# A change to a kernel

A Trainium2 kernel in raw Bass. Each change is traced through the code before it is run; then its result is given, and at the end why.

## The inputs

From the reference program:

~~~python
D_MODEL = 1024
BATCH = 1
SEQ = 512
DEPTH = 1
GRID_W = 64
CTX_LEN = 256
N_HEADS = 8
N_KV_HEADS = 2
HEAD_DIM = 64
WINDOW = 128
BLOCK = 128
ROPE_BASE = 10000.0
M_HEADS = 4
M_DIM = 128
CHUNK = 128
CONV_W = 3
ATT_WIDTH = N_HEADS * HEAD_DIM
KV_WIDTH = N_KV_HEADS * HEAD_DIM
M_WIDTH = M_HEADS * M_DIM
MIX_WIDTH = ATT_WIDTH + M_WIDTH
IN_SPLITS = (ATT_WIDTH, KV_WIDTH, KV_WIDTH, M_WIDTH, M_WIDTH, M_WIDTH, M_WIDTH, 4 * M_HEADS)
IN_COLS = sum(IN_SPLITS)
N_EXPERTS = 16
EXPERT_FF = 512
CAPACITY = 2
EPS = 1e-6
NEG = -1e30
f32 = jnp.float32
DEPTH_2 = 2
A_HEADS = 8
IDX_HEADS = 4
IDX_DIM = 64
TOPK_MAX = 256
B_HEADS = 4
B_VDIM = 2 * HEAD_DIM
D_A = A_HEADS * HEAD_DIM
D_B = B_HEADS * B_VDIM
FFN_HIDDEN = -(-8 * D_MODEL // (3 * 256)) * 256
ROPE_THETA = 10000.0
DENSE_Q_BLOCK = 128
SPARSE_Q_BLOCK = 32
POS_OFFSET_MAX = 4096
D_IN = sum(IN_WIDTHS)
_drawn_inputs = setup_inputs
def setup_inputs(seed=0):
    out = dict(first_inputs(seed))
    for name, value in second_inputs(seed + 1).items():
        if name != "x":
            out[name + "_2"] = value
    return out
def setup_inputs(seed=0):
    import zlib
    import numpy as np
    out = dict(_drawn_inputs(seed))
    spreads = {}
    factors = {'norm1_w': 6.505,
     'norm2_w': 5.445,
     'q_norm_w': 8.0,
     'k_norm_w': 8.0,
     'sink': 8.0,
     'mlstm_norm_w': 5.97,
     'a_q_norm_2': 8.0,
     'a_k_norm_2': 8.0,
     'idx_k_norm_2': 5.566,
     'b_q_norm_2': 5.604,
     'b_k_norm_2': 6.222,
     'b_subln_2': 12.657,
     'ffn_norm_2': 2.829}
    for name, (base, spread) in spreads.items():
        noise = np.random.default_rng([zlib.crc32(name.encode()), seed]).standard_normal(out[name].shape)
        drawn = base * np.exp(spread * noise) if base else spread * noise
        out[name] = __import__('jax').numpy.asarray(drawn.astype(out[name].dtype))
    for name, factor in factors.items():
        out[name] = (out[name] * factor).astype(out[name].dtype)
    return out
~~~

## The kernel

This version passes the check below. Parts that the changes do not touch are left out, as marked.

~~~python
import numpy as np
import concourse.bass as bass
from concourse import mybir
from contextlib import ExitStack
F32 = mybir.dt.float32
F32R = mybir.dt.float32r
I32 = mybir.dt.int32
ALU = mybir.AluOpType
ACT = mybir.ActivationFunctionType
X = mybir.AxisListType.X
NEG = -1e30
EPS = 1e-6
# ... lines 13 to 47 left out
class Nothing:
    def op(self, *args, **kw):
# ... lines 50 to 56 stand in the diff
    def up(self, ins, *events):
        self.n += 1
        ins.then_inc(self.sem, 1)
        for e in events:
            if self.counted:
                assert self.at[e] >= self.n, e
            else:
                self.at[e] = self.n
        return (self.sem, self.n)
    def __getitem__(self, event):
        return (self.sem, self.at[event] if self.counted else self.at.get(event, 0))
# ... lines 68 to 75 left out
class Queue:
    def __init__(self, e):
        self.e, self.met = e, {}
    def wait_ge(self, sem, value):
        if self.met.get(sem.name, 0) < value:
            self.e.wait_ge(sem, value)
            self.met[sem.name] = value
class Banks:
    def __init__(self, T, first=0, n=8, shared=None):
        self.T, self.i, self.first, self.n = T, 0, first, n
        self.held, self.emptied = (shared.held, shared.emptied) if shared else (set(), [[] for _ in range(8)])
    def one(self):
        b = self.i % self.n
        while self.first + b in self.held:
            b = (b + 1) % self.n
        self.i = b + 1
        self.held.add(self.first + b)
        return self.first + b
# ... lines 94 to 100 left out
    def clear(self, *banks):
        for b in banks:
            for signal, event in self.emptied[b]:
                self.T.wait_ge(*signal[event])
    def give(self, b, *events):
        self.held.discard(b)
        self.emptied[b] = events
# ... lines 108 to 110 left out
def body(nc, d, out, ctx):
    def sb(name, shape, dt=F32):
        return ctx.enter_context(nc.sbuf_tensor(name, shape, dt))
    def sem(name):
        return ctx.enter_context(nc.semaphore(name))
    PS = ctx.enter_context(nc.psum_tensor("PS", [128, 4096], F32))
    def ps(b, n=512, m=128):
        return PS[0:m, 512 * b:512 * b + n]
    kept = CST["tokens"][0]
    cst = sb("cst", [128, kept])
    def C(name, a=0, b=None, p=128, p0=0):
        o, w = CST[name]
        return cst[p0:p, o + a:o + (w if b is None else b)]
    ident = C("ident")
    XT = sb("XT", [128, 8, 512])
# ... lines 126 to 131 left out
    sb("halves", [128, 8192])
    OPH = nc.alloc_sbuf_tensor_at("OPH", [128, 8, 512], F32R, offset=hx)
    OPL = nc.alloc_sbuf_tensor_at("OPL", [128, 8, 512], F32R, offset=hx + 16384)
# ... lines 135 to 141 stand in the diff
    RC2 = sb("RC2", [128, 4, 64])
    RS2 = sb("RS2", [128, 4, 64])
    CO = sb("CO", [128, 4, 40])
    AC8 = sb("AC8", [128, 2, 64])
    DN = sb("DN", [128, 2, 16])
    pos = sb("pos", [128, 4], I32)
    NRAW, NHL, NRX = 4, 3, 7
# ... lines 149 to 152 left out
    def mem(name, at, n, dt=F32):
        return nc.alloc_sbuf_tensor_at(name, [128, n], dt, offset=base + 4 * at)
# ... lines 155 to 157 left out
    FM, RX, RT = mem("FM", 0, 10752), mem("RX", 10752, 6144), mem("RT", 16896, 4096, F32R)
    RXS = [RX[:, 1024 * i:1024 * i + 1024] for i in range(6)] + [mem("RX6", 29184, 1024)[:, :]]
    RO, RH = mem("RO", 20992, 4096, F32R), mem("RH", 25088, 4096, F32R)
    MY = mem("MY", 20992, 8192, F32R)
    AL = mem("AL", 6144, 24756)
    MR, MQ = mem("MR", 6144, 8192, F32R), mem("MQ", 26016, 1024)
# ... lines 164 to 169 stand in the diff
        after, gain = None, None
    seq = []
    slot_of = [None] * (NRAW + NRX)
# ... lines 173 to 175 left out
    def plan(w, per, ncols, split, wide=False, pad=None, own=None, pool=False, at=None, place=None):
        first = len(seq)
        for k0 in range(0, w.shape[0] // 128, per):
# ... lines 179 to 213 left out
    def plan_row(w, ncols, pool=False):
        return plan(w, 2 if ncols > 256 else 4, ncols, True, pool=pool)
    def plan_col(w, pool=False):
        return [plan(w[:, n0:n0 + 256], 4, 256, True, pool=pool) for n0 in range(0, w.shape[1], 256)]
    J = {}
# ... lines 219 to 244 left out
    J["mod"] += [mod_rest[0:8], mod_rest[8:16]]
    J["out"] = [[plan(d["w_out"][0][512 * x:512 * x + 512, n0:n0 + 256], 4, 256, True, pool=(x == 0 and n0 < 768))[0]
# ... lines 247 to 277 stand in the diff
        J["upa", l] = plan_col(d["w_up_a_2"][l])
        J["out2", l] = plan_col(d["w_out_2"][l])
# ... lines 280 to 285 left out
    def signal(name):
        signals.append(Signal(sem(name)))
        return signals[-1]
# ... lines 289 to 294 stand in the diff
    scored, weighed = signal("scored"), signal("weighed")
    summed = signal("summed")
    copy_v, copy_a = signal("copy_v"), signal("copy_a")
    copied = Either(copy_v, copy_a)
    set_v, set_a = signal("set_v"), signal("set_a")
    sq, root, rstd = signal("sq"), signal("root"), signal("rstd")
    squares = signal("squares")
    scaled, nhi, nlo = signal("scaled"), signal("nhi"), signal("nlo")
# ... lines 303 to 308 left out
    added = signal("added")
    moe_v, moe_a = signal("moe_v"), signal("moe_a")
# ... lines 311 to 361 left out
    RSTR = SM[:, 356:360]
# ... lines 363 to 369 left out
    AC = SM[:, 300:324].rearrange("p (a k) -> p a k", a=3)
# ... lines 371 to 457 left out
    def programs(T, V, A, G, Y):
        B = Banks(T)
        D = Banks(T, 3, 4, B)
        PB = places
# ... lines 462 to 468 left out
        def act_hi(upto):
            while nxt["hi"] < min(upto, end["hi"]):
                q = seq[nxt["hi"]]
                nxt["hi"] += 1
                if not q.split:
                    continue
                A.wait_ge(wsem[q.slot], q.loaded)
                if q.half_before:
                    A.wait_ge(*prod["w", q.half_before.i])
                if q.pad:
                    A.wait_ge(*zero_p["hi", q.i])
                    h, s = widen(q, q.hi), widen(q, q.raw)
                    if q.gain:
                        A.wait_ge(*set_v["ac", "modB"])
                    for k in range(8):
                        hi.up(A.e.activation(h[:, k], s[:, k], ACT.Copy, scale=q.gain(k) if q.gain else 1.0), ("k", q.i, k),
                              *([("w", q.i)] if k == 7 else []))
                else:
                    hi.up(A.e.activation(q.fhi, q.flat, ACT.Copy), ("w", q.i))
        def dve_lo(upto):
            while nxt["lo_v"] < min(upto, end["lo_v"]):
                q = seq[nxt["lo_v"]]
                nxt["lo_v"] += 1
                if not q.split or q.pool:
                    continue
                if q.pad:
                    V.wait_ge(*zero_p["lo", q.i])
                    h, l, s = widen(q, q.hi), widen(q, q.lo), widen(q, q.raw)
                    for k in range(8):
                        V.wait_ge(*hi["k", q.i, k])
                        ends = [("w", q.i)] if k == 7 else []
                        if q.gain:
                            lo_v.up(V.e.scalar_tensor_tensor(l[:, k], s[:, k], q.gain(k), h[:, k].bitcast(F32),
                                                             ALU.mult, ALU.subtract), *ends)
                        else:
                            lo_v.up(V.e.tensor_tensor(l[:, k], s[:, k], h[:, k].bitcast(F32), ALU.subtract), *ends)
                else:
                    V.wait_ge(*hi["w", q.i])
                    lo_v.up(V.e.tensor_tensor(q.flo, q.flat, q.fhi.bitcast(F32), ALU.subtract), ("w", q.i))
# ... lines 508 to 517 left out
                    zero_p.up(G.e.tensor_copy(q.hi, zero), ("hi", q.i))
# ... lines 519 to 522 left out
        def take(i):
            q = seq[i]
            if q.split:
                T.wait_ge(*hi["w", i])
                T.wait_ge(*lo["w", i])
            else:
                T.wait_ge(wsem[q.slot], q.loaded)
            return q
# ... lines 531 to 534 left out
        def pe_rows(key, pieces, lhs, tiles, ncols, operand, emptied, after, between=lambda n: None):
# ... lines 536 to 556 left out
        def pe_cols(key, columns, rhs, N, operand, emptied, after):
            for c, pieces in enumerate(columns):
                bs = [B.one(), B.one()]
                K = sum(seq[i].kc for i in pieces)
# ... lines 561 to 581 left out
        def pe_sum(st, k, SQ, N):
            if k == 0:
                PB[st] = B.one()
                B.clear(PB[st])
            T.wait_ge(*sq[st, k])
            summed.up(T.e.matmul(ps(PB[st], N), C("ones"), SQ[:, k % SQ.shape[1], 0:N], start=(k == 0), stop=(k == 7)), (st, k))
            if k == 7:
                B.give(PB[st], (root, st))
# ... lines 590 to 597 left out
        def dve_rstd(st, N, R_):
            V.wait_ge(*root[st])
            rstd.up(V.e.reciprocal(R_[:, 0:N], R_[:, 0:N]), st)
        def dve_norm(nm, dst, src, N, by, shift, R_, TMP, between=lambda s: None):
# ... lines 602 to 618 left out
        def act_norm(nm, dst, N, shift, TMP, between=lambda k: None):
# ... lines 620 to 717 left out
                row_v.up(V.e.tensor_copy(o[:, :, 1, :], o[:, :, 0, :]), (r, "rows"))
# ... lines 719 to 721 left out
                row_v.up(V.e.tensor_copy(o[:, 320:384], o[:, 256:320]), (r, "rows"))
# ... lines 723 to 981 left out
        SHIFT = {"x1": lambda k: mod[:, 0, k, 0:1], "c1": lambda k: mod[:, 0, k, 1:2], "x2": lambda k: mod[:, 3, k, 0:1]}
        BY = {"x1": lambda k: AC[:, 0, k:k + 1], "c1": lambda k: AC[:, 1, k:k + 1], "x2": lambda k: AC[:, 2, k:k + 1]}
# ... lines 984 to 1232 left out
        def pe_block_turned(name, src, tidied, ring=B):
# ... lines 1234 to 1245 left out
        def dve_block_split(name, low, high, gain=None):
# ... lines 1247 to 1459 left out
        def rows(dr, ap, a=0, n=1):
# ... lines 1461 to 1516 left out
            step(V.e.tensor_tensor(aarg, mcol, mlast, ALU.subtract), "rows")
# ... lines 1518 to 1529 left out
        HN = in_(AR1, 16776, 1056).rearrange("p (d h e) -> p d h e", d=2, h=4)
# ... lines 1531 to 1606 left out
                    prod.up(T.e.matmul(ps(b2), C("ident", 32 * dr + h, 32 * dr + h + 1, 36).to_broadcast([36, 128]), MM,
                                       start=True, stop=True), ("mb", dr, h))
# ... lines 1609 to 1736 left out
        def dve_cells():
# ... lines 1738 to 1779 left out
            for n in range(11):
                if n < 8:
# ... lines 1782 to 1786 left out
                    hn, dn = HN[:, dr, :, 0:129], DN[:, dr, :]
# ... lines 1788 to 1837 left out
        def raw_halves(k):
            if k < 4:
                return OPH[:, k, :], OPL[:, k, :]
            return RT[:, 1024 * (k - 4):1024 * (k - 4) + 512], RT[:, 1024 * (k - 4) + 512:1024 * (k - 4) + 1024]
        def act_gained(nm, m):
            if nm == "x2":
                nhi.up(A.e.activation(raw_halves(m)[0], XT[:, m, :], ACT.Copy), (nm, m))
            else:
                nhi.up(A.e.activation(OPH[:, m, :], XT[:, m, :], ACT.Copy, scale=vc(nm[0], 8 * nm[1] + m)), (nm, m))
        def dve_gained(nm, m):
            V.wait_ge(*nhi[nm, m])
            if nm == "x2":
                high, low = raw_halves(m)
# ... lines 1851 to 1854 left out
        def act_square_added(key, m, SQ):
            if m >= 2:
                A.wait_ge(*squares[key, m - 1])
            sq.up(A.e.activation(SQ[:, min(m, 1), :], XT[:, m, :], ACT.Square), (key, m))
        def dve_square_added(key, m, SQ):
            if m > 1:
                V.wait_ge(*squares[key, m - 1])
            V.wait_ge(*sq[key, m])
            squares.up(V.e.tensor_tensor(SQ[:, 0, :], SQ[:, 0, :], SQ[:, 1, :], ALU.add), (key, m))
        def pe_sum_added(key, SQ):
            PB[key] = B.one()
            B.clear(PB[key])
            T.wait_ge(*squares[key, 6])
            T.e.matmul(ps(PB[key]), C("ones"), SQ[:, 0, :], start=True, stop=False)
# ... lines 1869 to 1880 left out
        def act_add_cols(key, columns, SQ, stat, nm=None):
            for c, pieces in enumerate(columns):
                for i in pieces:
                    act_hi(i + 3)
                if stat:
                    for m in (2 * c, 2 * c + 1):
                        A.wait_ge(*added[key, m])
# ... lines 1888 to 1892 left out
        def pe_add_cols(key, columns, rhs, operand, SQ, stat, also=lambda m: None):
            def after(m):
# ... lines 1895 to 1906 left out
            mm = mm3(ps(PB["router"]), (q.hi[:, k, :], q.lo[:, k, :]), raw_halves(k), k == 0, k == 7)
# ... lines 1908 to 1910 left out
        def pe_router_bias():
            q = seq[J["router"][0]]
            T.wait_ge(wsem[q.slot], q.loaded)
# ... lines 1914 to 1917 left out
                mm = T.e.matmul(ps(b, 16), SHIFT["x2"](k).to_broadcast([128, 128]), q.raw[:, k, :], start=(k == 0), stop=(k == 7))
# ... lines 1919 to 1937 left out
        def pool_out():
            G.wait_ge(*prod["cell", 7])
            pool_lo(J["router"][0] + 1)
        def summed_up(l):
            return {"x2": "out", 0: "moe", 1: ("ffo", 0, 1)}[l]
        def pe_root_rows(l):
            T.wait_ge(*root[summed_up(l)])
            b = B.one()
            B.clear(b)
            for t in range(4):
                mm = T.e.transpose(ps(b)[:, t:t + 1], RST[0:1, 128 * t:128 * t + 128], ident[0:1, 0:1])
# ... lines 1949 to 1955 stand in the diff
        sm = in_(FM, 8448, 16)
        GC, OF = in_(FM, 8464, 8), in_(FM, 8472, 8)
        AFX = mem("AFX", 8480, 192, F32R)[:, :].rearrange("p (t g a) -> p t g a", t=4, g=8)
        A16 = [in_(FM, 512 * i, 512)[0:16, :] for i in range(2)]
        T16 = in_(FM, 1024, 128)[0:16, :]
# ... lines 1961 to 2064 stand in the diff
        def pe_gate_up(g):
            PB["gu", g] = (B.one(), B.one())
            B.clear(*PB["gu", g])
# ... lines 2068 to 2078 stand in the diff
            B.give(PB["gu", g][1], (moe_v, ("act", g)))
        def pe_act_turned(g):
            T.wait_ge(*moe_v["act", g])
# ... lines 2082 to 2100 left out
        def pe_down(g):
            b = B.two()
# ... lines 2103 to 2117 stand in the diff
            g0, g1 = BACK[part]
            for g in range(g0, g1):
                T.wait_ge(*moe_v["oht", g])
            for m in ms:
                b = B.one()
                B.clear(b)
                for g in range(g0, g1):
                    T.wait_ge(*moe_v["y", g, m // 4])
# ... lines 2126 to 2131 left out
        def pe_moe():
# ... lines 2133 to 2142 left out
            T.wait_ge(*moe_v["aff"])
            b = B.one()
            B.clear(b)
            for t in range(4):
                mm = T.e.transpose(PS[0:16, 512 * b + 128 * t:512 * b + 128 * t + 128], AFF[:, t, :], ident)
# ... lines 2148 to 2155 stand in the diff
            for q in range(4):
                mm = T.e.transpose(ps(b)[:, 16 * q:16 * q + 16], A16[1][:, 128 * q:128 * q + 128], ident[0:16, 0:16])
# ... lines 2158 to 2160 left out
            T.wait_ge(*moe_v["mk"])
# ... lines 2162 to 2164 left out
            for r in range(3):
                mm = T.e.matmul(ps(b, 64)[:, 16 * r + 16:64].rearrange("p (t e) -> p t e", e=16), C("ones"),
                                MK[:, r, :].unsqueeze(1).to_broadcast([128, 3 - r, 16]), start=False, stop=(r == 2))
# ... lines 2168 to 2189 stand in the diff
                    pe_down(s - 1)
                if s < 8:
                    pe_act_turned(s)
            pe_back(4, range(0, 4))
        def pe_moe_last(n):
# ... lines 2195 to 2215 stand in the diff
                    A.wait_ge(*prod["gu", s, 0])
# ... lines 2217 to 2246 stand in the diff
            end["lo_v"] = J["idx", 0][0]
            V.wait_ge(*turned["rows", "x2"])
            V.wait_ge(*rstd.up(V.e.reciprocal(RSTR, ps(PB["rows", "x2"], 4)), ("rows", "x2")))
            V.wait_ge(*prod["router bias"])
# ... lines 2251 to 2255 left out
            step(V.e.tensor_tensor(LG, LG, sm[:, 0:4].unsqueeze(2).to_broadcast([128, 4, 16]), ALU.subtract), "far")
            V.wait_ge(*moe_a["exp"])
# ... lines 2258 to 2266 stand in the diff
                t8 = T16[:, 8 * (r % 2):8 * (r % 2) + 8]
                step(V.e.max(t8, A16[r % 2]))
# ... lines 2269 to 2272 left out
            V.wait_ge(*prod["slot"])
            step(V.e.scalar_tensor_tensor(SL, ps(PB["slot"], 64).rearrange("p (t e) -> p t e", t=4), 1.0, MK, ALU.add, ALU.mult),
                 "slot")
            step(V.e.tensor_scalar(SL, SL, -1.0, None, ALU.add))
            def onehot(x, q):
                moe_v.up(V.e.tensor_tensor(
# ... lines 2279 to 2301 stand in the diff
                    dve_back(back_at[s])
                if s:
                    for n in range(2):
                        high, low = ye(s - 1, n)
                        V.wait_ge(*moe_a["y", s - 1, n])
                        moe_v.up(V.e.scalar_tensor_tensor(low, ps(PB["y", s - 1] + n), GC[:, s - 1:s], high.bitcast(F32),
                                                          ALU.mult, ALU.subtract), ("y", s - 1, n))
# ... lines 2309 to 2320 stand in the diff
        HEADS_BEST = [("head", i, h) for i in (1, 2, 3) for h in range(4)]
        HEADS_BEST += [("best", i, x) for i in (1, 2, 3) for x in range(16)]
# ... lines 2323 to 2325 left out
        def index(l, who):
            for what, i, x in HEADS_BEST:
                n = 128 * (i + 1)
                score = SCO[i - 1]
                if what == "head" and who == "pe":
# ... lines 2331 to 2333 left out
                    for t in range(i + 1):
                        T.wait_ge(*copied[("idx", l), t, "q"])
                        T.wait_ge(*copied[("idx", l), t, "k"])
# ... lines 2337 to 2359 left out
                elif what == "best" and who == "dve":
# ... lines 2361 to 2365 left out
                    V.wait_ge(*idx_v.up(V.e.match_replace(z, t8, a, -3.0e38)))
# ... lines 2367 to 2371 left out
            for _ in range(n):
                next(steps_, None)
# ... lines 2374 to 2380 stand in the diff
            elif n == 1:
                pe_root_rows(1)
# ... lines 2383 to 2407 left out
        def pe_row_tile(q, m, t, b, key, i):
# ... lines 2409 to 2411 left out
            ends = [("w", i)] if t == 3 else []
# ... lines 2413 to 2419 left out
        def act_rows2(l):
# ... lines 2421 to 2423 left out
            for t in range(4):
                p = ps(PB[("idx", l), t], 324)
                A.wait_ge(*prod[("idx", l), t])
# ... lines 2427 to 2432 left out
            for n in ("bq", "bk", "bv"):
                key = (n, l)
                r0_ = rope_no.get((key, 0))
                for m, i in enumerate(J[key]):
                    act_hi(i + 3)
                    if m == 3:
                        for t in range(4):
# ... lines 2440 to 2444 left out
                            elif t % 2:
                                copy_a.up(A.e.activation(row_value(key, t), ps(PB[key, t]), ACT.Copy,
                                                         scale=RSTR[:, t:t + 1]), (key, t))
# ... lines 2448 to 2452 left out
        def dve_rows2(l):
# ... lines 2454 to 2456 left out
            for t in range(4):
                p = ps(PB[("idx", l), t], 324)
                V.wait_ge(*prod[("idx", l), t])
                V.wait_ge(*rstd["rows", l])
                idx_v.up(V.e.tensor_scalar(IW[:, t, :], p[:, 320:324], RSTR[:, t:t + 1], 0.0625, ALU.mult, ALU.mult), ("iw", l, t))
                dve_rope(first + t)
# ... lines 2463 to 2468 stand in the diff
                r0_ = rope_no.get((key, 0))
                dve_table(("aq" if n == "bv" else n) + str(l), RC2[:, :, :], RS2[:, :, :])
# ... lines 2471 to 2535 left out
        def pe_between(l):
# ... lines 2537 to 2554 left out
            for g, pieces in enumerate(J["gate", l]):
                bs = [D.one(), D.one()]
                for n, i in enumerate(pieces):
                    q = take(i)
                    for j in range(2):
# ... lines 2560 to 2566 left out
                        ends = [("w", i)] if j else []
# ... lines 2568 to 2610 left out
        def act_between(l):
            first = rope_no[("aq", l), 0]
            for y in range(UPB0 + 20):
# ... lines 2614 to 2632 left out
                if at:
# ... lines 2634 to 2636 left out
                    mix_a.up(A.e.activation(tile, tile, ACT.Tanh, scale=0.5,
                                            bias=vc("gb", 16 * l + 8 * (g % 2) + 2 * (g // 2) + j)), ("g", l, g, j))
# ... lines 2639 to 2960 left out
        def pe_ffn(l):
            for f, (c0, c1) in enumerate(PARTS):
                for c, both in enumerate(J["ffi", l, f]):
                    bs = [[B.one() for _ in range(2)] for _ in range(2)]
                    for x, pieces in enumerate(both):
                        for n, i in enumerate(pieces):
                            q = take(i)
                            for j in range(2):
# ... lines 2969 to 2975 left out
                                ends = [("w", i)] if j else []
# ... lines 2977 to 3008 left out
        def dve_ffn(l):
            dve_rstd(("out2", l), 512, RST)
            V.wait_ge(*rstd["out2", l])
# ... lines 3012 to 3036 left out
        def pe_result():
            for k in range(8):
                T.wait_ge(*added[("ffo", 1, 1), k])
# ... lines 3040 to 3080 left out
        def vector_engine():
# ... lines 3082 to 3084 left out
            dve_proj1()
            dve_att1()
            dve_cells()
# ... lines 3088 to 3094 stand in the diff
                dve_mix(l)
                dve_ffn(l)
# ... lines 3097 to 3107 left out
        def sync_engine():
            wide = False
            sync_tokens()
            for q in seq:
                if q.i == J["mv"][0]:
                    sync_setup()
                if q.before:
                    p = q.before
                    if p.split:
                        Y.wait_ge(*hi["w", p.i])
                        Y.wait_ge(*lo["w", p.i])
                        if p.gain:
                            Y.wait_ge(*prod["router bias"])
                    else:
# ... lines 3122 to 3129 stand in the diff
                    Y.e.dma_start(TOKENS[:, :], d["cst"][:, kept:]).then_inc(s_tokens, 16)
                Y.e.dma_start(q.raw, q.src.rearrange("(k p) n -> p k n", p=128)).then_inc(wsem[q.slot], 16)
            n = 0
            for t in range(4):
                for f in range(2):
                    Y.wait_ge(*copied["or", t, f])
# ... lines 3136 to 3138 left out
            Y.wait_ge(s_out, n)
# ... lines 3140 to 3169 left out
~~~

## The check

Each version is built for the chip and then run in the instruction-level simulator with its race detector on. The run must end, and the outputs must be finite and agree with the reference within bounds. A version can fail by a data race, a semaphore race, a deadlock, NaN or inf, wrong values, a read of memory that it has not written, or a refusal by the build. The simulator fills memory that was never written with NaN and refuses most reads of bytes that still belong to an earlier tile. The race detector takes semaphore waits and drains, with what follows from them, as order. Queue order serves between TensorE's matmuls and transposes, except in the row-tile case below; on another engine it does not order a compute instruction's write after an earlier compute instruction's read, whatever the distance. It also counts as data races, when nothing orders them, two engines on one PSUM bank and 32-partition quadrant, reads included; two matmuls from different row tiles of one tiling mode into one bank and quadrant; and two Pool instructions in which different Q7 cores both read or both write the same 16 partitions, the cores being counted from each operand's start partition. A wait on an engine's compute instruction covers its earlier compute instructions. Most reads of SBUF or PSUM bytes last written under another tensor's name are refused, padding included.

## Change 1, to the kernel above

~~~diff
--- before.py
+++ after.py
@@ -50,7 +50,7 @@
         return self
     wait_ge = then_inc = dma_start = matmul = transpose = activation = op
     tensor_copy = tensor_tensor = tensor_scalar = scalar_tensor_tensor = tensor_reduce = op
-    tensor_tensor_scan = tensor_tensor_reduce = reciprocal = memset = max = match_replace = op
+    tensor_tensor_scan = tensor_tensor_reduce = reciprocal = memset = max = match_replace = indirect_dma_start = op
 class Signal:
     def __init__(self, sem):
         self.sem, self.n, self.at, self.counted = sem, 0, {}, False
@@ -135,7 +135,8 @@
     XP = nc.alloc_sbuf_tensor_at("XP", [128, 8, 1024], F32, offset=hx)
     RST = sb("RST", [128, 512])
     RB = sb("RB", [128, 1288])
-    RSH = sb("RSH", [128, 8], F32R)
+    IDX = sb("IDX", [128, 8], mybir.dt.uint32)
+    XROWS = nc.dram_tensor("rows_dram", (512, 1024), F32, kind="Internal").ap()
     VT = sb("VT", [128, 256])
     MOD = sb("MOD", [128, 96])
     SM = sb("SM", [128, 512])
@@ -164,6 +165,9 @@
     FF, FR = mem("FF", 6144, 3072), mem("FR", 9216, 20480, F32R)
     ORM = mem("ORM", 6144, 4096)
     TOKENS = mem("TOKENS", 30208, 512)
+    XTOK = mem("XTOK", 25088, 4096)[:, :].rearrange("p (t f) -> p t f", t=4)
+    ONCE = mem("ONCE", 16896, 12288)
+    H3 = mem("H3", 18944, 1296, F32R)
     def in_(t, o, n):
         return t[:, o:o + n]
     class Piece:
@@ -247,31 +251,39 @@
                  for n0 in range(0, 1024, 256)] for x in range(2)]
     J["router"] = plan(d["w_router"][0], 8, 16, True, pad=16, own=(RH[:, 0:1024], RH[:, 1024:2048]))
     seq[J["router"][0]].gain = lambda k: SM[:, 316 + k:317 + k]
-    EXTRA = {NRAW + NRX + j: i for j, i in enumerate((2, 3, 6, 7, 0, 1, 4, 5))}
-    EXTRA.update({2 * (NRAW + NRX) + 8 + j: i for j, i in enumerate((2, 3, 6, 7))})
-    made, places_x = [0], {}
-    def expert_piece(w):
-        x = EXTRA.get(made[0])
+    once = lambda j: ONCE[:, 1024 * j:1024 * j + 1024]
+    PLACES = [(XP[:, x, :], "out") for x in (2, 3, 6, 7)] + [(in_(FM, 6144 + 1024 * j, 1024), "out") for j in range(2)]
+    PLACES += [(XP[:, x, :], "router") for x in (0, 1, 4, 5)] + [(once(j), "router") for j in range(4)]
+    PLACES += [(once(j), "stored") for j in range(8, 12)] + [(once(j), "slots") for j in range(4, 8)]
+    made = [0]
+    def expert_piece(w, per, n):
+        j = made[0] - NRAW - NRX
         made[0] += 1
-        if x is None:
-            return plan(w, 2, 512, False, True)[0]
-        i = plan(w, 2, 512, False, True, at=XP[:, x, :], place=places_x.get(x))[0]
-        if x not in places_x:
-            seq[i].after = "rows" if x in (0, 1, 4, 5) else "out"
-        places_x[x] = seq[i].slot
+        if not 0 <= j < len(PLACES):
+            return plan(w, per, n, False, True)[0]
+        at, after = PLACES[j]
+        i = plan(w, per, n, False, True, at=at)[0]
+        seq[i].after = after
         return i
-    both = lambda w, g, k0, n0: [expert_piece(w[0, 2 * g + i, k0:k0 + 256, n0:n0 + 512]) for i in range(2)]
+    both = lambda w, g, k0, per: [expert_piece(w[0, 2 * g + i, k0:k0 + 128 * per, :], per, w.shape[3]) for i in range(2)]
     for g in range(9):
         if g < 8:
-            J["gu", g] = [[both(w, g, 256 * n, 0) for n in range(4)] for w in (d["w_gate"], d["w_up"])]
+            J["gu", g] = [[both(w, g, 256 * n, 2) for n in range(4)] for w in (d["w_gate"], d["w_up"])]
         if g:
-            J["dn", g - 1] = [[both(d["w_down"], g - 1, 256 * m, 512 * n) for m in range(2)] for n in range(2)]
+            J["dn", g - 1] = [both(d["w_down"], g - 1, 128 * k, 1) for k in range(4)]
     ROWS2 = (("idx", 1536, 324), ("bq", 1860, 512), ("bk", 2372, 512), ("bv", 2884, 512), ("aq", 0, 512),
              ("ak", 512, 512), ("av", 1024, 512))
     for l in range(2):
         w = d["w_in_2"][l]
         for name, n0, n in ROWS2:
-            J[name, l] = plan_row(w[:, n0:n0 + n], n, pool=True)
+            if (name, l) == ("idx", 0):
+                J[name, l] = []
+                for m in range(4):
+                    own = (H3[:, 0:648], H3[:, 648:1296]) if m == 3 else None
+                    J[name, l] += plan(w[256 * m:256 * m + 256, n0:n0 + n], 2, n, True, pool=True, at=XP[:, 4 + m, :], own=own)
+                    seq[J[name, l][m]].after = "back"
+            else:
+                J[name, l] = plan_row(w[:, n0:n0 + n], n, pool=True)
         J["gate", l] = [plan(w[:, n0 + 1024 * x:n0 + 1024 * x + 256], 4, 256, True, pool=True)
                         for n0 in range(3396, 4420, 256) for x in range(2)]
         J["upb", l] = plan_col(d["w_up_b_2"][l], pool=True)
@@ -289,6 +301,7 @@
     wsem = [sem(f"raw{i}") for i in range(len(loads))]
     s_vr, s_c, s_rb, s_bg, s_x, s_cx, s_out = (sem("s_" + n) for n in ("vr", "c", "rb", "bg", "x", "cx", "out"))
     s_cc, s_id, s_tokens = sem("s_cc"), sem("s_id"), sem("s_tokens")
+    s_rows, s_slots = sem("s_rows"), [sem(f"s_slots{i}") for i in range(3)]
     hi, lo_v, lo_p, zero_p = signal("hi"), signal("lo_v"), signal("lo_p"), signal("zero_p")
     lo = Either(lo_v, lo_p)
     prod, turned = signal("prod"), signal("turned")
@@ -1949,7 +1962,8 @@
             PB["rows", l] = b
             turned.up(mm, ("rows", l))
             B.give(b, (rstd, ("rows", l)))
-        XG = in_(FM, 0, 8192).rearrange("p (k s) -> p k s", k=8)
+        XG = in_(FM, 0, 3072).rearrange("p (r k s) -> p r k s", r=3, k=8)
+        GX = in_(FM, 3072, 3072).rearrange("p (r f) -> p r f", r=3)
         OHT = RT[:, 0:2048].rearrange("p (g n) -> p g n", g=4)
         OH = RO[:, :].rearrange("p (t s) -> p t s", t=4)
         LG, AFF, MK, SL = (in_(FM, 8192 + 64 * i, 64).rearrange("p (t e) -> p t e", t=4) for i in range(4))
@@ -1961,104 +1975,104 @@
         LT = in_(FM, 4096, 512)[0:16, :]
         AG = in_(FM, 8704, 1024).rearrange("p (i n) -> p i n", i=2)
         AE = in_(FM, 9728, 1024).rearrange("p (i k n) -> p i k n", i=2, k=4)
-        SQM = in_(FM, 6144, 1024).rearrange("p (i n) -> p i n", i=2)
+        SQM = in_(FM, 6144, 1536).rearrange("p (i n) -> p i n", i=3)
         ae_copy = lambda g: "v" if g % 2 else "a"
         BACK = ((0, 2), (2, 4), (4, 6), (6, 7), (7, 8))
         part_of = {g: part for part, (g0, g1) in enumerate(BACK) for g in range(g0, g1)}
         back_at = {4: 0, 5: 1, 7: 2, 8: 3}
         turned_at = {3: (0, 1, 2, 3), 6: (4, 5), 7: (6, 7)}
-        def hrow(k):
-            return (RH if k < 4 else RT)[:, 1024 * (k % 4):1024 * (k % 4) + 1024].rearrange("p (a t n) -> p a t n", a=2, t=4)
         def ye(g, n):
             if g < 4:
                 return OPH[:, 2 * g + n, :], OPL[:, 2 * g + n, :]
             o = 2048 * (g - 4) + 512 * n
             return MY[:, o:o + 512], MY[:, o + 1024:o + 1536]
-        def pe_hrow(k):
-            for a, src in enumerate(raw_halves(k)):
+        def pe_token_rows():
+            for m in range(8):
+                T.wait_ge(*added["out", m])
+            for t in range(4):
+                for f in range(2):
+                    b = B.one()
+                    B.clear(b)
+                    for j in range(4):
+                        mm = T.e.transpose(ps(b)[:, 128 * j:128 * j + 128], XT[:, 4 * f + j, 128 * t:128 * t + 128], ident)
+                    PB["token rows", t, f] = b
+                    turned.up(mm, ("token rows", t, f))
+                    B.give(b, (copy_a, ("token rows", t, f)))
+        def act_token_rows():
+            A.wait_ge(*rstd["rows", "x2"])
+            for t in range(4):
+                for f in range(2):
+                    A.wait_ge(*turned["token rows", t, f])
+                    done = copy_a.up(A.e.activation(XTOK[:, t, 512 * f:512 * f + 512], ps(PB["token rows", t, f]), ACT.Copy,
+                                                    scale=RSTR[:, t:t + 1]), ("token rows", t, f))
+                A.wait_ge(*done)
+                A.e.dma_start(XROWS[128 * t:128 * t + 128, :], XTOK[:, t, :]).then_inc(s_rows, 16)
+        def pool_gathered(g):
+            G.wait_ge(*moe_v["index", g // 2])
+            if g >= 3:
+                G.wait_ge(*turned["xg", g - 3, 1])
+            G.e.indirect_dma_start(GX[:, g % 3, :], None, XROWS[:, :],
+                                   bass.IndirectOffsetOnAxis(ap=IDX[:, g:g + 1], axis=0)).then_inc(s_slots[g % 3], 16)
+        def pe_gathered(g):
+            T.wait_ge(s_slots[g % 3], 16 * (g // 3 + 1))
+            for h in range(2):
                 b = B.one()
                 B.clear(b)
-                for q in range(4):
-                    mm = T.e.transpose(ps(b)[:, 128 * q:128 * q + 128], src[:, 128 * q:128 * q + 128].bitcast(F32), ident)
-                PB["hr", k, a] = b
-                turned.up(mm, ("hr", k, a))
-                B.give(b, (copy_a, ("hr", k, a)))
-        def pe_gather(k, x):
-            b = B.one()
-            B.clear(b)
-            for a in range(2):
-                T.wait_ge(*copy_a["hr", k, a])
-            T.wait_ge(*moe_v["oh", x, 3])
-            for q in range(4):
-                for a in range(2):
-                    mm = T.e.matmul(ps(b, 256), hrow(k)[:, a, q, :], OH[:, q, 256 * x:256 * x + 256],
-                                    start=(q == 0 and a == 0), stop=(q == 3 and a == 1))
-            PB["xg", k, x] = b
-            prod.up(mm, ("xg", k, x))
-            B.give(b, (moe_v, ("xg", k, x)))
-        BEHIND = {1: 1, 2: 2, 3: 3}
-        def pe_gather_root(x):
-            T.wait_ge(*rstd["slots"])
-            T.wait_ge(*moe_v["oh", x, 3])
-            b = B.one()
-            B.clear(b)
-            for q in range(4):
-                for a in range(2):
-                    mm = T.e.matmul(ps(b, 256), RSH[:, 4 * a + q:4 * a + q + 1].to_broadcast([128, 128]),
-                                    OH[:, q, 256 * x:256 * x + 256], start=(q == 0 and a == 0), stop=(q == 3 and a == 1))
-            PB["rg", x] = b
-            prod.up(mm, ("rg", x))
-            B.give(b, (copy_a, ("rg", x)))
-        RG = RST[:, :].rearrange("p (i n) -> p i n", i=2)
-        def act_gathered(x):
-            A.wait_ge(*prod["rg", x])
-            if x >= 2:
-                A.wait_ge(*moe_v["xg", 7, x - 2])
-            copy_a.up(A.e.activation(RG[:, x % 2, :], ps(PB["rg", x], 256), ACT.Copy), ("rg", x))
-            for k in range(8):
-                o = XG[:, k, 256 * x:256 * x + 256]
-                A.wait_ge(*moe_v["xg", k, x])
-                copy_a.up(A.e.activation(o, o, ACT.Identity, bias=SHIFT["x2"](k)), ("xg", k, x))
-        def dve_gathered(x, between=lambda k: None):
-            V.wait_ge(*copy_a["rg", x])
-            for k in range(8):
-                V.wait_ge(*prod["xg", k, x])
-                moe_v.up(V.e.scalar_tensor_tensor(XG[:, k, 256 * x:256 * x + 256], ps(PB["xg", k, x], 256), BY["x2"](k),
-                                                  RG[:, x % 2, :], ALU.mult, ALU.mult), ("xg", k, x))
-                between(k)
-        def pe_slots():
+                for j in range(4):
+                    mm = T.e.transpose(ps(b)[:, 128 * j:128 * j + 128], GX[:, g % 3, 512 * h + 128 * j:512 * h + 128 * j + 128], ident)
+                PB["xg", g, h] = b
+                turned.up(mm, ("xg", g, h))
+                B.give(b, (copied, ("xg", g, h)))
+        def act_gathered(g):
+            A.wait_ge(*turned["xg", g, 0])
+            if g >= 3:
+                A.wait_ge(*prod["gu", g - 3, 1])
+            for k in range(4):
+                copy_a.up(A.e.activation(XG[:, g % 3, k, :], ps(PB["xg", g, 0])[:, 128 * k:128 * k + 128], ACT.Identity,
+                                         bias=SHIFT["x2"](k), scale=BY["x2"](k)), *([("xg", g, 0)] if k == 3 else []))
+        def dve_gathered(g):
+            V.wait_ge(*turned["xg", g, 1])
+            if g >= 3:
+                V.wait_ge(*prod["gu", g - 3, 1])
+            for k in range(4, 8):
+                copy_v.up(V.e.tensor_scalar(XG[:, g % 3, k, :], ps(PB["xg", g, 1])[:, 128 * k - 512:128 * k - 384],
+                                            BY["x2"](k), SHIFT["x2"](k), ALU.mult, ALU.add), *([("xg", g, 1)] if k == 7 else []))
+        def pe_slots(x):
             b = B.one()
             B.clear(b)
             T.wait_ge(*moe_v["affinities"])
-            for g in range(8):
-                T.wait_ge(*moe_v["oh", g // 2, 3])
+            T.wait_ge(*moe_v["oh", x, 3])
+            for j in range(2):
+                g = 2 * x + j
                 for q in range(4):
-                    mm = T.e.matmul(ps(b)[:, 6 * g:6 * g + 6], OH[:, q, 128 * g:128 * g + 128], AFX[:, q, g, :],
+                    mm = T.e.matmul(ps(b)[:, 6 * j:6 * j + 6], OH[:, q, 128 * g:128 * g + 128], AFX[:, q, g, :],
                                     start=(q == 0), stop=(q == 3))
-            PB["slots"] = b
-            prod.up(mm, "slots")
-            B.give(b, (moe_v, "slots"))
+            PB["slots", x] = b
+            prod.up(mm, ("slots", x))
+            B.give(b, (moe_v, ("slots", x)))
         def dve_affinities():
             A3 = AFF.rearrange("p t (g a) -> p t g a", a=2)
             V.wait_ge(*moe_v.up(V.e.tensor_scalar(AFX[:, :, :, 0:2], A3, 1.0, None, ALU.mult)))
             moe_v.up(V.e.tensor_tensor(AFX[:, :, :, 2:4], A3, AFX[:, :, :, 0:2].bitcast(F32), ALU.subtract))
             moe_v.up(V.e.tensor_copy(AFX[:, :, :, 4:6], C("token").unsqueeze(2).unsqueeze(3).to_broadcast([128, 4, 8, 2])),
                      "affinities")
-        def dve_slots():
-            V.wait_ge(*prod["slots"])
-            p6 = ps(PB["slots"], 48).rearrange("p (g a) -> p g a", a=6)
-            V.wait_ge(*moe_v.up(V.e.tensor_copy(OF, p6[:, :, 4]), "of"))
+        def dve_slots(x):
+            V.wait_ge(*prod["slots", x])
+            p6 = ps(PB["slots", x], 12).rearrange("p (g a) -> p g a", a=6)
+            c = slice(2 * x, 2 * x + 2)
+            moe_v.up(V.e.tensor_copy(IDX[:, c], p6[:, :, 4]), ("index", x))
+            moe_v.up(V.e.tensor_copy(OF[:, c], p6[:, :, 4]))
             for i in range(2):
                 h = slice(64 * i, 64 * i + 64)
-                moe_v.up(V.e.tensor_copy(GC[h], p6[h, :, i]), ("high gates", i))
-            V.wait_ge(*moe_v["high gates", 1])
+                t = moe_v.up(V.e.tensor_copy(GC[h, c], p6[h, :, i]))
+            V.wait_ge(*t)
             for i in range(2):
                 h = slice(64 * i, 64 * i + 64)
-                moe_v.up(V.e.tensor_tensor(GC[h], GC[h], p6[h, :, 2 + i], ALU.add), *(["slots"] if i else []))
+                t = moe_v.up(V.e.tensor_tensor(GC[h, c], GC[h, c], p6[h, :, 2 + i], ALU.add), *([("slots", x)] if i else []))
+            V.wait_ge(*t)
         def dve_onehot_turned(g):
             if g < 4:
                 V.wait_ge(s_tokens, 16)
-                V.wait_ge(*prod["xg", 7, 3])
             else:
                 V.wait_ge(*prod[("moe", part_of[g - 4]), 7])
             moe_v.up(V.e.tensor_scalar(OHT[:, g % 4, :], TOKENS[:, :], OF[:, g:g + 1], None, ALU.is_equal), ("oht", g))
@@ -2068,11 +2082,12 @@
             for j in range(2):
                 b = PB["gu", g][j]
                 for n, pieces in enumerate(J["gu", g][j]):
+                    if j == 0 and n in (0, 2):
+                        T.wait_ge(*copied["xg", g, n // 2])
                     qs = [take(p) for p in pieces]
                     for k in range(2):
                         for i, q in enumerate(qs):
-                            s0 = 64 * (2 * g + i)
-                            mm = T.e.matmul(PS[64 * i:64 * i + 64, 512 * b:512 * b + 512], XG[:, 2 * n + k, s0:s0 + 64],
+                            mm = T.e.matmul(PS[64 * i:64 * i + 64, 512 * b:512 * b + 512], XG[:, g % 3, 2 * n + k, 64 * i:64 * i + 64],
                                             q.raw[:, k, :], start=(n == 0 and k == 0), stop=(n == 3 and k == 1))
                     prod.up(mm, *[("w", p) for p in pieces], *([("gu", g, j)] if n == 3 else []))
             B.give(PB["gu", g][0], (moe_a, ("silu", g)))
@@ -2103,15 +2118,18 @@
             PB["y", g] = b
             B.clear(b, b + 1)
             T.wait_ge(*copied["ae", g])
-            for n in range(2):
-                o = 512 * (b + n)
-                for m, pieces in enumerate(J["dn", g][n]):
-                    qs = [take(p) for p in pieces]
-                    for k in range(2):
-                        for i, q in enumerate(qs):
-                            mm = T.e.matmul(PS[64 * i:64 * i + 64, o:o + 512], AE[:, g % 2, 2 * m + k, 64 * i:64 * i + 64],
-                                            q.raw[:, k, :], start=(m == 0 and k == 0), stop=(m == 1 and k == 1))
-                    prod.up(mm, *[("w", p) for p in pieces], *([("y", g, n)] if m == 1 else []))
+            for k, pieces in enumerate(J["dn", g]):
+                qs = [take(p) for p in pieces]
+                for n in range(2):
+                    o = 512 * (b + n)
+                    for i, q in enumerate(qs):
+                        mm = T.e.matmul(PS[64 * i:64 * i + 64, o:o + 512], AE[:, g % 2, k, 64 * i:64 * i + 64],
+                                        q.raw[:, 0, 512 * n:512 * n + 512], start=(k == 0), stop=(k == 3))
+                    ends = [("w", p) for p in pieces] if n else []
+                    if k == 3:
+                        ends.append(("y", g, n))
+                    if ends:
+                        prod.up(mm, *ends)
             for n in range(2):
                 B.give(b + n, (moe_v, ("y", g, n)))
         def pe_back(part, ms):
@@ -2148,8 +2166,7 @@
             PB["aff"] = b
             turned.up(mm, "aff")
             B.give(b, (moe_v, "aff16"))
-            for k in range(8):
-                pe_hrow(k)
+            pe_token_rows()
             T.wait_ge(*moe_v["mask"])
             b = B.one()
             B.clear(b)
@@ -2168,22 +2185,14 @@
             PB["slot"] = b
             prod.up(mm, "slot")
             B.give(b, (moe_v, "slot"))
-            pe_gather_root(0)
-            for k in range(8):
-                pe_gather(k, 0)
+            for x in range(4):
+                pe_slots(x)
+            pe_gathered(0)
             for s in range(9):
-                if s in (0, 2, 4, 6):
-                    for k in range(8):
-                        T.wait_ge(*copy_a["xg", k, s // 2])
                 if s < 8:
                     pe_gate_up(s)
-                if s < 4:
-                    if s:
-                        pe_gather_root(BEHIND[s])
-                        for k in range(8):
-                            pe_gather(k, BEHIND[s])
-                    else:
-                        pe_slots()
+                if s < 7:
+                    pe_gathered(s + 1)
                 if s in back_at:
                     pe_back(back_at[s], range(8))
                 if s:
@@ -2195,21 +2204,33 @@
             if n < 2:
                 pe_back(4, range(4 + 2 * n, 6 + 2 * n))
             elif n == 2:
-                pe_sum_added("moe", SQM)
-                pe_sum("moe", 7, SQM, 512)
+                PB["moe"] = B.one()
+                B.clear(PB["moe"])
+                T.wait_ge(*squares["moe", 6])
+                T.e.matmul(ps(PB["moe"]), C("ones"), SQM[:, 0, :], start=True, stop=False)
+                T.wait_ge(*sq["moe", 7])
+                summed.up(T.e.matmul(ps(PB["moe"]), C("ones"), SQM[:, square_at(7), :], start=False, stop=True), ("moe", 7))
+                B.give(PB["moe"], (root, "moe"))
             else:
                 pe_root_rows(0)
+        def square_at(m):
+            return 0 if m == 0 else 1 + m % 2
+        def act_moe_square(m):
+            if m >= 3:
+                A.wait_ge(*squares["moe", m - 2])
+            sq.up(A.e.activation(SQM[:, square_at(m), :], XT[:, m, :], ACT.Square), ("moe", m))
+        def dve_moe_square(m):
+            V.wait_ge(*sq["moe", m])
+            if m > 1:
+                V.wait_ge(*squares["moe", m - 1])
+            squares.up(V.e.tensor_tensor(SQM[:, 0, :], SQM[:, 0, :], SQM[:, square_at(m), :], ALU.add), ("moe", m))
         def act_moe():
             end["hi"] = J["idx", 0][0]
             A.wait_ge(*prod["router"])
             moe_a.up(A.e.activation(LT, ps(PB["router"], 512, 16), ACT.Copy), "logits")
             A.wait_ge(*moe_v["far"])
             moe_a.up(A.e.activation(LG, LG, ACT.Exp), "exp")
-            for k in range(8):
-                for a in range(2):
-                    A.wait_ge(*turned["hr", k, a])
-                    copy_a.up(A.e.activation(hrow(k)[:, a].rearrange("p t n -> p (t n)"), ps(PB["hr", k, a]), ACT.Copy),
-                              ("hr", k, a))
+            act_token_rows()
             act_gathered(0)
             for s in range(9):
                 if s < 8:
@@ -2217,30 +2238,32 @@
                     if s >= 2:
                         A.wait_ge(*turned["ae", s - 2])
                     moe_a.up(A.e.activation(AG[:, s % 2, :], ps(PB["gu", s][0]), ACT.Silu), ("silu", s))
-                if s < 4:
-                    if s:
-                        act_gathered(BEHIND[s])
+                if s < 7:
+                    act_gathered(s + 1)
                 if s:
                     act_out_of(s - 1)
                 if s < 8:
                     copy_act("a", s)
-            A.wait_ge(*prod["gu", 7, 1])
             end["hi"] = len(seq)
-            act_hi(J["idx", 0][0] + 3)
-            for m in range(8):
-                A.wait_ge(*added[("moe", 4), m])
-                act_gained(("an", 0), m)
-                act_square_added("moe", m, SQM)
+            for m in range(9):
+                if m < 4:
+                    act_hi(J["idx", 0][m] + 1)
+                if m < 8:
+                    A.wait_ge(*added[("moe", 4), m])
+                    act_gained(("an", 0), m)
+                if m:
+                    act_moe_square(m - 1)
             act_root("moe", 512, RST)
         def act_out_of(g):
-            A.wait_ge(*moe_v["slots"])
-            if g >= 4:
-                A.wait_ge(*prod["xg", 7, 3])
+            A.wait_ge(*moe_v["slots", g // 2])
             for n in range(2):
                 A.wait_ge(*prod["y", g, n])
                 moe_a.up(A.e.activation(ye(g, n)[0], ps(PB["y", g] + n), ACT.Copy, scale=GC[:, g:g + 1]), ("y", g, n))
         def pool_moe():
             end["lo_p"] = J["idx", 0][0]
+            G.wait_ge(s_rows, 64)
+            for g in range(8):
+                pool_gathered(g)
         def dve_moe():
             def step(ins, *events):
                 V.wait_ge(*moe_v.up(ins, *events))
@@ -2258,9 +2281,7 @@
             step(V.e.tensor_reduce(sm[:, 4:8], LG, X, ALU.add))
             step(V.e.reciprocal(sm[:, 8:12], sm[:, 4:8]))
             step(V.e.tensor_tensor(AFF, LG, sm[:, 8:12].unsqueeze(2).to_broadcast([128, 4, 16]), ALU.mult), "aff")
-            t = rstd.up(V.e.tensor_scalar(RSH[:, 0:4], RSTR, 1.0, None, ALU.mult))
-            V.wait_ge(*t)
-            rstd.up(V.e.tensor_tensor(RSH[:, 4:8], RSTR, RSH[:, 0:4].bitcast(F32), ALU.subtract), "slots")
+            dve_affinities()
             V.wait_ge(*turned["aff"])
             step(V.e.tensor_copy(A16[0], PS[0:16, 512 * PB["aff"]:512 * PB["aff"] + 512]), "aff16")
             for r in range(8):
@@ -2279,23 +2300,20 @@
                     OH[:, q, 256 * x:256 * x + 256].rearrange("p (e s) -> p e s", e=4),
                     C("iota").unsqueeze(1).to_broadcast([128, 4, 64]),
                     SL[:, q, 4 * x:4 * x + 4].unsqueeze(2).to_broadcast([128, 4, 64]), ALU.is_equal), ("oh", x, q))
-            for q in range(4):
-                onehot(0, q)
-            dve_gathered(0, lambda k: onehot(1, k // 2) if k % 2 else None)
-            for x in (2, 3):
+            for x in range(4):
                 for q in range(4):
                     onehot(x, q)
-            dve_affinities()
+                if x:
+                    dve_slots(x - 1)
+            dve_slots(3)
+            dve_gathered(0)
             for s in range(9):
                 if s < 8:
                     V.wait_ge(*moe_a["silu", s])
                     V.wait_ge(*prod["gu", s, 1])
                     moe_v.up(V.e.tensor_tensor(AG[:, s % 2, :], AG[:, s % 2, :], ps(PB["gu", s][1]), ALU.mult), ("act", s))
-                if s < 4:
-                    if s:
-                        dve_gathered(BEHIND[s])
-                    else:
-                        dve_slots()
+                if s < 7:
+                    dve_gathered(s + 1)
                 for g in turned_at.get(s, ()):
                     dve_onehot_turned(g)
                 if s in back_at:
@@ -2309,12 +2327,13 @@
                 if s < 8:
                     copy_act("v", s)
             for m in range(8):
-                if m >= 2:
-                    dve_square_added("moe", m - 1, SQM)
                 dve_add(("moe", 4), m, lambda m: mod[:, 5, m, 0:1])
                 if m:
                     dve_gained(("an", 0), m - 1)
+                if m >= 3:
+                    dve_moe_square(m - 2)
             dve_gained(("an", 0), 7)
+            dve_moe_square(6)
         def dve_back(part):
             for m in range(8):
                 dve_add(("moe", part), m, lambda m: mod[:, 5, m, 0:1])
@@ -2374,7 +2393,6 @@
         def dve_rstd_rows(l):
             V.wait_ge(*turned["rows", l])
             rstd.up(V.e.reciprocal(RSTR, ps(PB["rows", l], 4)), ("rows", l))
-            dve_rstd(summed_up(l), 512, RST)
         def pe_ffn_last(n):
             if n == 0:
                 pe_sum(summed_up(1), 7, SQ5, 512)
@@ -2463,6 +2481,7 @@
                 if t:
                     dve_rope_end(first + t - 1)
             dve_rope_end(first + 3)
+            dve_rstd(summed_up(l), 512, RST)
             index_ = index(l, "dve")
             for n in ("bq", "bk", "bv"):
                 key = (n, l)
@@ -3088,7 +3107,6 @@
             dve_out()
             dve_moe()
             end["lo_v"] = len(seq)
-            dve_lo(J["idx", 0][0] + 3)
             for l in range(2):
                 index_ = dve_rows2(l)
                 dve_att2(l, index_)
@@ -3122,8 +3140,14 @@
                         Y.wait_ge(*prod["w", p.i])
                 elif q.after == "out":
                     Y.wait_ge(*prod["out", 7])
-                elif q.after == "rows":
-                    Y.wait_ge(*turned["hr", 3, 1])
+                elif q.after == "router":
+                    Y.wait_ge(*prod["router"])
+                elif q.after == "stored":
+                    Y.wait_ge(s_rows, 64)
+                elif q.after == "slots":
+                    Y.wait_ge(*prod["slots", 3])
+                elif q.after == "back":
+                    Y.wait_ge(*prod[("moe", 1), 7])
                 elif NRAW <= q.slot < NRAW + NRX and not wide:
                     Y.wait_ge(*prod["w", J["out"][1][0]])
                     wide = True
~~~

### Trace

1. Hunks in order.
 - `Nothing` gains `indirect_dma_start`.
 - `RSH` goes. `IDX` (uint32, [128,8]) and the DRAM tensor `XROWS` (512x1024) come.
 - New views: `XTOK` at words 25088..29184, `ONCE` at 16896..29184, `H3` at 18944..20240.
 - `PLACES` gives 22 single-use places to expert pieces. Down weights become 128 x 1024 pieces. The four idx pieces of layer 0 go to `XP[:, 4 + m, :]` with `after = "back"`, and piece 3 gets `H3` halves.
 - `s_rows` and three `s_slots` are added.
 - The one-hot gather becomes PE transposes, a store, Pool indirect DMAs into `GX` and transposes into `XG`.
 - `SQM` grows to three tiles. Slots are handled in four parts. The tail of the block is reordered, `dve_rstd` moves, one `dve_lo` goes, and the sync engine gets new waits.

2. Token rows. Are the bytes of `XTOK` free? They are `RH`, which holds the router halves. `act_moe` first does `A.wait_ge(*prod["router"])`, then `act_token_rows`. Each store follows `A.wait_ge(*done)`, and all four add 16 to `s_rows`. Pool waits for the full 64, so the rows have landed before the first gather. The Trainium skill (DMA: Bandwidth & Descriptors) says that only the full count means landed data. The wait for 64 closes the question.

3. Gathers. `pool_gathered(0)` waits for `("index", 0)`, written by `tensor_copy(IDX[:, c], ...)`. `GX[:, 0]` is words 3072..4096 and `GX[:, 1]` is 4096..5120, over `LT`. PE reads of `LT` precede `pe_slots` in its queue, and the index waits for `prod["slots", x]`. g=3 waits for `turned["xg", 0, 1]`, which followed the wait for `s_slots[0]` at 16, so that semaphore has one DMA in flight. The last, g=7, uses slot 1 and PE waits for 48: g=1, 4, 7 give 16, 32, 48. The counts agree.

4. `XG`. Tile 0 is 0..1024 over `A16`, tile 1 covers `T16`. ACT waits for `turned["xg", 0, 0]`, behind the slot matmuls and so behind the DVE mask work. For g=3 both writers wait for `prod["gu", 0, 1]`. PE waits for half 0 before n=0 and half 1 before n=2. Scale and bias are [128,1] operands for ACT, and the DVE `tensor_scalar` takes two of one dtype. PSUM banks are released by `copied`, half 0 from ACT and half 1 from DVE. No gap is left.

5. Single-use places. Made number 11 is j=0. gu 0 uses made 0..15, gu 1 uses 16..31, dn 0 begins at 32. `once(0..3)` are j=10..13, made 21..24. `once(8..11)` are made 25..28. `once(4..7)` are made 29..32, the last being the first dn 0 piece. `once(0..3)` lie on `RT`, whose halves are read by the router, and wait for `prod["router"]`. `once(4..7)` lie on `OH` and wait for `prod["slots", 3]`. Is the removed wait before `OHT` missed? It is written at s=3 after `V.wait_ge(*prod["gu", s, 1])`, past gu 1. `ye(4, n)` on `MY` follows `prod["y", 4, n]`, past dn 0. The FM places 6144..8192 wait for `prod["out", 7]`; whether left-out square buffers lie there cannot be seen.

6. Down product. k=0..3, n=0,1: `start=(k == 0)`, `stop=(k == 3)`, in banks b and b+1. Partitions 0..63 and 64..127 are different quadrants, so one clear does not touch the other. At k=3, n=0 carries only `("y", g, 0)` and n=1 carries the weights and `("y", g, 1)`. Sound.

7. Squares. m=0 is in tile 0; m=1,3,5,7 in tile 2; m=2,4,6 in tile 1. ACT at m=3 waits for `squares["moe", 1]`, at m=7 for squares 5. DVE does squares 1..5 in the loop for m=3..7, then 6. DVE at m=3 needs sq 1, which ACT issues in its trip 2 after `added` 2. PE waits for squares 6 and sq 7. No cycle.

8. The idx pieces at `XP[:, 4 + m, :]`. `OPL` starts at `hx + 16384`; `XP` tiles are 4096 bytes, so `XP[:, 4, :]` is exactly `OPL[:, 0:2, :]`. The load waits for `prod[("moe", 1), 7]`, by which PE has read every `ye` of groups 0..3. The load is therefore safe. Each piece occupies 648 words, that is all of `OPL[:, 2m]` and 136 words of `OPL[:, 2m+1]`.

9. Who reads those raw bytes, and who next writes them? ACT makes the high half in `act_hi(J["idx", 0][m] + 1)`. `plan(..., True, pool=True, at=XP[:, 4 + m, :], own=own)` leaves the low half to Pool: `dve_lo` skips with `if not q.split or q.pool: continue`. The low half is raw minus high, so Pool must read the raw piece after `hi["w", i]`. Meanwhile `act_gained(("an", 0), 0)` writes `OPH[:, 0, :]` and raises `nhi`, and DVE runs `dve_gained(("an", 0), m - 1)`. Its store line in the non-x2 branch is left out; the pairing with `OPH[:, m, :]` makes the target `OPL[:, m, :]`.

10. Does anything order Pool's read of piece 0 before DVE's write of `OPL[:, 0, :]`? First ACT trip: `act_hi(J["idx", 0][0] + 1)`, then `act_gained(0)`. This orders ACT's own read, since DVE does `V.wait_ge(*nhi[nm, m])`. Pool's read starts from that same high half and runs beside it. DVE gets to gained 0 at m=1 after `dve_add(("moe", 4), 1)`, which depends on PE's `pe_back(4, range(0, 4))`, issued at the end of `pe_moe` before any `take` of an idx piece. So PE's wait on `lo` is not in the chain either. `pool_moe` ends at `end["lo_p"] = J["idx", 0][0]`, so low halves of idx come later on Pool, and no printed DVE line waits on `lo_p`.

11. Later pieces. m=4 on DVE comes behind PE's `pe_moe_last(0)`, interleaved with the row product; that may cover piece 0, too late for `OPL[:, 0]` and `OPL[:, 1]`. Piece 1 lies on `OPL[:, 2:4]`, whose gained 2 at m=3 is likewise unprotected.

12. Remaining places. `dve_rstd(summed_up(l), 512, RST)` moves behind the ropes but stays before the bq, bk, bv loop. `H3` covers `once(2)` and part of `once(3)`, consumed in gu 1, and is disjoint from `OHT` at 16896..18944. Dropping `dve_lo(J["idx", 0][0] + 3)` does no harm for Pool-owned pieces.

13. Weighing. The gather path, the places and the semaphore counts hold. The unordered pair is Pool's read of idx raw piece 0 and DVE's write of the same `OPL` bytes. It rests on one left-out store target and on no left-out wait standing there. The race detector should report it first, and a late Pool would also compute a wrong low half. Forecast: a data race in SBUF.

Verdict before the run: it fails with a data race (chance of passing: 36 in 100).

### Result

The version failed with a data race.

~~~text
RaceCondition: Single-core race (core 0)
WRITE(OPL_50) without proper synchronization with prior op READ(XP_51) which is Pool instruction #89, but this WRITE is only synchronized with Pool instructions through #80.
Prior Instruction I-18969 :  PL TensorTensor wait:S[hi]>=47 out=[dt.float32r@WLO_53_set+1024:[[3072, 128], [1, 648]]] in=[dt.float32@XP_51_set+4096:[[8192, 128], [1, 648]], dt.float32@WHI_52_set+1024:[[3072, 128], [1, 648]]] op=AluOpType.subtract  update:S[lo_p]++1
Current Instruction I-13010 : DVE TensorScalarPtr wait:S[nhi]>=25 out=[dt.float32r@OPL_50_set:[[4096, 128], [1, 512]]] in=[dt.float32@XT_set:[[4096, 128], [1, 512]], dt.float32@VT_set+128:[[256, 128], [1, 1]], dt.float32@OPH_49_set:[[4096, 128], [1, 512]]] op0=AluOpType.mult reverse0=False op1=AluOpType.subtract reverse1=False apply_transpose=False is_tensor_scalar_addr=False is_scalar_tensor_tensor=True is_tensor_tensor_scan=False negate_second_output=False  update:S[nlo]++1
~~~

## Trying a fix

Step 10 found it. Pool #89 is the low half of idx piece 0, reading `XP[:, 4, :]` (offset 4096). The DVE write with `nhi>=25` is `dve_gained(("an", 0), 0)` into `OPL[:, 0, :]`, ordered only behind Pool #80. Step 11 names the later pieces.

~~~diff
--- before.py
+++ after.py
@@ -2330,4 +2330,5 @@
                 dve_add(("moe", 4), m, lambda m: mod[:, 5, m, 0:1])
                 if m:
+                    V.wait_ge(*lo_p["w", J["idx", 0][(m - 1) // 2]])
                     dve_gained(("an", 0), m - 1)
                 if m >= 3:
~~~

Piece p covers `OPL[:, 2 * p:2 * p + 2]`, so waiting for its low half before gained 2p orders Pool's read; gained 7 follows the wait for piece 3. ACT makes high half p in trip p, needing only additions up to p - 1, so no printed cycle appears. The risk is a left-out Pool wait or half set that needs later DVE work, or a hidden race, perhaps over `H3`. The odds favour a pass. Chance of passing: 75 in 100.

The patched version passed the check.

The run confirms that Pool's low halves arrive without a cycle and that no second fault shows; it was in the simulator, not on a chip. The patch cures the fault: each wait names the piece whose bytes DVE overwrites next. It holds those writes, and the DVE work queued behind them, until Pool's reads are done, and it keeps the `XP` places. The four waits were tested together, so those for pieces 1 to 3 are not proven needed one by one.

## Why change 1 failed

The rule comes from the check: two accesses by different engines to the same bytes, at least one of them a write, need an order that follows from semaphore waits or drains. DVE's wait on `nhi` orders ACT's own earlier read of the raw piece, not Pool's, which waits only for ACT's `hi` and may still be running. Before the change `plan_row` placed the idx pieces with no `at=` on `XP`, so no printed line laid them on `OPL`.

A chip is exposed too: the Trainium skill (the architecture overview) calls unsynchronized concurrent access to the same memory a real hazard. A late Pool read would give a wrong low half (not run).

The trace in hindsight. Steps 8 to 10 decided it, and they hold.

Recounted: 22 places, made 21..24 for `once(0..3)`, made 32 for the first dn 0 piece, `s_slots` 16, 32, 48, and 2 × 324 = 648 words.

Step 9 guessed the left-out store target `OPL[:, m, :]`; I-13010 confirms it for m=0. The sync through #80 settles step 13's doubt about a left-out wait. Step 11's further pairs, such as piece 1 on `OPL[:, 2:4]`, are not in the message; the patched version still lays those pieces there and waits for each. Step 5's doubt about the FM places is settled by the pass only for the checker.

To carry over. When a staged weight is moved onto the bytes of a later operand, list every engine that reads the raw piece, the low-half subtraction on Pool included, and check that the operand's writer is ordered after each of those reads, by a wait of its own or by what follows from other waits, not only after ACT's.
